# A change to a kernel

A Trainium2 kernel in raw Bass. Each change is traced through the code before it is run; then its result is given, and at the end why.

## The inputs

From the reference program:

~~~python
D_MODEL = 1024
BATCH = 1
SEQ = 256
DEPTH = 2
N_MEM = 256
N_EVEN = (DEPTH + 1) // 2
N_ODD = DEPTH // 2
EPS = 1e-6
ROPE_THETA = 10000.0
GLA_HEADS = 4
GLA_DK = D_MODEL // 16
GLA_DV = D_MODEL // 8
GLA_GATE_RANK = 16
GLA_TAU = 16.0
GLA_CHUNK = 64
SB_HEADS = 8
SB_DH = D_MODEL // 16
SB_Q_BLOCK = 128
MOBA_HEADS = 8
MOBA_DH = D_MODEL // 16
MOBA_BLOCK = 256
MOBA_TOPK = 3
MOBA_Q_BLOCK = 64
RG_WIDTH = D_MODEL // 2
RG_BLOCKS = 8
RG_BDIM = RG_WIDTH // RG_BLOCKS
RG_CONV = 4
RG_C = 8.0
XA_HEADS = 4
XA_DH = D_MODEL // 8
PEER_HEADS = 8
PEER_NKEYS = 128
PEER_N = PEER_NKEYS * PEER_NKEYS
PEER_DQ = D_MODEL // 4
PEER_TOPK = 16
PEER_T_BLOCK = 128
EVEN_WIDTHS = (GLA_HEADS * GLA_DK, GLA_HEADS * GLA_DK, GLA_HEADS * GLA_DV, GLA_HEADS * GLA_DV,
               GLA_GATE_RANK, SB_HEADS * SB_DH, SB_HEADS * SB_DH, SB_HEADS * SB_DH)
EVEN_IN = sum(EVEN_WIDTHS)
EVEN_OUT = GLA_HEADS * GLA_DV + SB_HEADS * SB_DH
ODD_IN = sum(ODD_WIDTHS)
~~~

The reference program's inputs, by name, type and shape:

~~~text
x: float32 [1, 256, 1024]
mem: float32 [1, 256, 1024]
positions: int32 [1, 256]
ev_norm: float32 [1, 1024]
ev_w_in: float32 [1, 1024, 3088]
ev_gla_gate_up: float32 [1, 16, 256]
ev_gla_gate_b: float32 [1, 256]
ev_gla_out_norm: float32 [1, 128]
ev_w_out: float32 [1, 1024, 1024]
od_norm: float32 [1, 1024]
od_w_in: float32 [1, 1024, 2560]
od_q_norm: float32 [1, 64]
od_k_norm: float32 [1, 64]
od_conv_w: float32 [1, 4, 512]
od_conv_b: float32 [1, 512]
od_gate_a_w: float32 [1, 8, 64, 64]
od_gate_a_b: float32 [1, 512]
od_gate_x_w: float32 [1, 8, 64, 64]
od_gate_x_b: float32 [1, 512]
od_lambda: float32 [1, 512]
od_w_out: float32 [1, 1024, 1024]
xa_norm: float32 [2, 1024]
xa_mem_norm: float32 [2, 1024]
xa_wq: float32 [2, 1024, 512]
xa_wkv: float32 [2, 1024, 1024]
xa_q_norm: float32 [2, 128]
xa_k_norm: float32 [2, 128]
xa_wo: float32 [2, 512, 1024]
ffn_norm: float32 [2, 1024]
peer_wq: float32 [2, 1024, 2048]
peer_subkeys: float32 [2, 8, 2, 128, 128]
peer_u: float32 [2, 16384, 1024]
peer_v: float32 [2, 16384, 1024]
~~~

## The kernel

This version passes the check below. Parts that the changes do not touch are left out, as marked.

~~~python
import math
from contextlib import ExitStack
import concourse.bass as bass
import numpy as np
from concourse import mybir
D = 1024
T = 256
M = 256
P = 128
KC = D // P
TT = T // P
LAYERS = 2
BANKS = 8
BANK = 512
EPS = 1e-6
EXP_LN_SET = 6
GLA_H, GLA_DK, GLA_DV, GLA_RANK, GLA_TAU = 4, 64, 128, 16, 16.0
GLA_CHUNK = 64
SB_H, SB_D = 8, 64
MO_H, MO_D = 8, 64
RG_W, RG_CONV, RG_C = 512, 4, 8.0
RG_B = 64
XA_H, XA_D = 4, 128
PE_H, PE_K, PE_KEYS, PE_DQ = 8, 16, 128, 128
EXPERTS = PE_KEYS * PE_KEYS
PAIRS = PE_H * PE_K
EV = dict(gq=0, gk=256, gv=512, gr=1024, gg=1536, sq=1552, sk=2064, sv=2576)
OD = dict(mq=0, mk=512, mv=1024, rx=1536, rg=2048)
RING = 4
BLOCK = 4096
VECS = {}
# ... lines 32 to 38 left out
NVEC = sum(n for _, n in VECS.values())
LEVELS = [P >> i for i in range(8)]
CONSTS = {}
# ... lines 42 to 45 left out
NCONST = sum(n for _, n in CONSTS.values())
G = 8
TURNS = T // G
RECTS = ((0, 1, 16, 0), (1, 3, 8, 16), (4, 4, 4, 40), (8, 8, 1, 56))
CANDS = 64
LATE_EXP = 4
LATE_FLIP = 6
LATE_IN = 8
def constants():
    c = np.zeros((P, NCONST), np.float32)
    def put(name, a):
        at, n = CONSTS[name]
        c[:, at:at + n] = np.asarray(a, np.float32).reshape(P, n)
# ... lines 59 to 76 left out
def picks():
    p, f = np.arange(3 * G)[:, None], np.arange(G * P)[None, :]
    return (p // 3 == f // P).astype(np.dtype("bfloat16"))
def weight_blocks(d):
    def cols(w, at, n=512):
        return w[:, at:at + n].rearrange("(k p) n -> p k n", p=P)
    out = []
    def memory(l):
        out.append((f"xk{l}", cols(d[f"xa_wkv{l}"], 0), f"xk{l}.1"))
        out.append((f"xv{l}", cols(d[f"xa_wkv{l}"], 512), f"xv{l}.1"))
    def rest(l):
        out.append((f"xq{l}", cols(d[f"xa_wq{l}"], 0), f"xq{l}.1"))
        out.append((f"xo{l}", cols(d[f"xa_wo{l}"], 0, 1024), f"xo{l}.3"))
        for b in range(4):
            out.append((f"pq{l}{b}", cols(d[f"peer_wq{l}"], 512 * b), f"pq{l}.{2 * b + 1}"))
        out.append((f"sub{l}", d["subkeys"][l], f"ps{l}.7"))
# ... lines 93 to 107 left out
    def attention(score, flip, mix, heads, per_mix):
        for h in range(heads + 2):
            if h < heads:
                jobs.append(f"{score}{h}")
            if 0 <= h - 1 < heads:
                jobs.append(f"{flip}{h - 1}")
            if h - 2 >= 0 and (h - 2) % per_mix == 0:
                jobs.append(f"{mix}{(h - 2) // per_mix}")
    def memory(l):
        jobs.extend([f"xk{l}.{i}" for i in range(2)] + [f"xkn{l}.{i}" for i in range(2)])
        jobs.extend(f"xv{l}.{i}" for i in range(2))
    def cross(l):
        jobs.append(f"norm_xa{l}")
        jobs.extend([f"xq{l}.{i}" for i in range(2)] + [f"xqn{l}.{i}" for i in range(2)])
        attention(f"xs{l}.", f"xt{l}.", f"xm{l}.", XA_H, 1)
        jobs.extend(f"xo{l}.{i}" for i in range(4))
    def peer(l):
        jobs.append(f"norm_ffn{l}")
        jobs.extend(f"pq{l}.{i}" for i in range(8))
        jobs.extend(f"xr{l}.{i}" for i in range(4))
        jobs.extend(f"ps{l}.{i}" for i in range(8))
        jobs.append(f"pt{l}")
# ... lines 130 to 152 left out
def trunk(nc, d, out_d):
    F, I32, U32, BF = mybir.dt.float32, mybir.dt.int32, mybir.dt.uint32, mybir.dt.bfloat16
    ACT, ALU, AX = mybir.ActivationFunctionType, mybir.AluOpType, mybir.AxisListType
    X = AX.X
    JOB = psum_jobs()
    BLOCKS = weight_blocks(d)
    AT = {name: b for b, (name, _, _) in enumerate(BLOCKS)}
    with ExitStack() as ctx:
        def sb(name, shape, dt=F):
            return ctx.enter_context(nc.sbuf_tensor(name, shape, dt))
        def sem(name):
            return ctx.enter_context(nc.semaphore(name))
# ... lines 165 to 180 left out
        vM = kv[:, 1024:2048].rearrange("p (m n) -> p m n", n=512)
        red = sb("red", [P, T])
        rstd = sb("rstd", [P, T])
        small = sb("small", [P, 256])
        idxT = sb("idxT", [P, T], U32)
# ... lines 186 to 193 left out
        def const(name):
            at, n = CONSTS[name]
            return cst[:, at:at + n]
        def vec(name):
            at, n = VECS[name]
            return vecs[:, at:at + n]
# ... lines 200 to 262 left out
        row_a, row_at, line = sqb[:, 1792:1920], sqb[:, 1920:2048], sqb[:, 1536:1664]
        i16 = rstd[:].bitcast(U32).rearrange("p (c k) -> p c k", k=PE_K)
        eidx, gates = red[:, 0:PAIRS], red[:, PAIRS:2 * PAIRS]
        slot = [arena[:, j * 2 * D:(j + 1) * 2 * D] for j in range(G)]
        x_parts = arena[:, 12288:15360].bitcast(BF).rearrange("p (t c d) -> p t c d", c=3, d=D)
# ... lines 268 to 270 left out
        psum = ctx.enter_context(nc.psum_tensor("psum", [P, BANKS, BANK], F))
# ... lines 272 to 279 left out
        act_chain, dve_chain = sem("act_chain"), sem("dve_chain")
# ... lines 281 to 335 left out
        block = ctx.enter_context(nc.Block())
        def full(eng, name):
            n = JOB[name]
            eng.wait_ge(psum_full[n % BANKS], n // BANKS + 1)
            return psum[:, n % BANKS, :]
        def bank_free(name):
            return psum_free[JOB[name] % BANKS]
        def copied(eng, *names):
            for name in names:
                n = JOB[name]
                eng.wait_ge(psum_free[n % BANKS], n // BANKS + 1)
        def parts(name, n):
            return [f"{name}{i}" for i in range(n)]
        def pairs(ap, n=T):
            return ap[:, 0:2 * n].rearrange("p (a t) -> p a t", t=n)
        NORM = {n: i + 1 for i, n in enumerate(["ev", "mem", "xa0", "ffn0", "od", "xa1", "ffn1"])}
        H = {n: i + 1 for i, n in enumerate(["ev", "xa0", "ffn0", "od", "xa1", "ffn1"])}
        HEAD = {"x0": 0, "m": XA_H, "x1": XA_H + MO_H}
        x_dram = nc.dram_tensor("x_parts", (LAYERS, T * 3, D), BF, kind="Internal").ap()
        def turns(engine, turn, stops=(), done=0):
            if done == 0:
                turn(0, 0)
            for stop, between in (*stops, (TURNS - 2, None)):
                with engine.Fori(done // 2, stop // 2) as n:
                    turn(2 * n + 1, 1)
                    turn(2 * n + 2, 0)
                if between:
                    between()
                done = stop
            turn(TURNS - 1, 1)
        @block.sync
        def _(sp):
# ... lines 368 to 373 left out
            def load(b):
                _, src, _ = BLOCKS[b]
                if b >= RING:
                    full(sp, BLOCKS[b - RING][2])
                dst = ring[:, b % RING, :]
                if len(src.shape) == 3:
                    dst = dst.rearrange("p (k n) -> p k n", n=src.shape[2])
                else:
                    dst = dst[:, 0:src.shape[1]]
                sp.dma_start(dst, src).then_inc(w_loaded[b % RING], 16)
# ... lines 384 to 401 left out
                def fetch(i, odd):
                    if not (isinstance(i, int) and i < 2):
                        sp.wait_ge(spread, G * i + (l * T - G))
                    sp.dma_start(row_turn[:, odd, :], x_dram[l, bass.ds(i * 3 * G, 3 * G), :]).then_inc(row_in[odd], 16)
# ... lines 406 to 410 left out
        def _(pe):
            seen = [0]
            def job(name):
                n = JOB[name]
                assert n == seen[0], (name, n, seen[0])
                seen[0] += 1
                if n >= BANKS:
                    pe.wait_ge(psum_free[n % BANKS], n // BANKS)
                return psum[:, n % BANKS, :], psum_full[n % BANKS]
            def weights(name, shape3=None):
                b = AT[name]
                pe.wait_ge(w_loaded[b % RING], 16 * (b // RING + 1))
                n = shape3 or 512
                return ring[:, b % RING, :].rearrange("p (k n) -> p k n", n=n)
            def mm(out, lhsT, rhs, start=True, stop=True):
                return nc.tensor.matmul(out, lhsT, rhs, start=start, stop=stop)
            def features(name, w, col, rhs, nk=KC):
                o, done = job(name)
                for j in range(2):
                    for k in range(nk):
                        last = mm(o[:, j * T:(j + 1) * T], w[:, k, col + j * P:col + (j + 1) * P],
                                  rhs[:, k, :], k == 0, k == nk - 1)
                last.then_inc(done, 1)
                return last
            def rows(name, w, lhs, tile):
                o, done = job(name)
                for k in range(KC):
                    last = mm(o, lhs[:, k, tile * P:(tile + 1) * P], w[:, k, :], k == 0, k == KC - 1)
                last.then_inc(done, 1)
            def norm(name):
                pe.wait_ge(summed, NORM[name])
                o, done = job(f"norm_{name}")
                mm(o[:, 0:T], ones, red[:]).then_inc(done, 1)
            def memory(l):
                pe.wait_ge(mem_ready, l + 1)
                w = weights(f"xk{l}")
                for i in range(2):
                    features(f"xk{l}.{i}", w, 2 * P * i, mh)
                for i in range(2):
                    pe.wait_ge(k_sq, 4 * l + i + 1)
                    o, done = job(f"xkn{l}.{i}")
                    mm(o, ones, sqb[:, i * 512:(i + 1) * 512]).then_inc(done, 1)
                w = weights(f"xv{l}")
                for i in range(2):
                    rows(f"xv{l}.{i}", w, mh, i)
            def attention(score, flip, mix, heads, per_mix):
                for h in range(heads + 2):
                    if h < heads:
                        score(h)
                    if 0 <= h - 1 < heads:
                        flip(h - 1)
                    if h - 2 >= 0:
                        mix(h - 2)
# ... lines 464 to 474 left out
                def score(h):
                    if h == 0:
                        pe.wait_ge(k_norm, 4 * l + 4)
                    o, done = job(f"xs{l}.{h}")
                    for q in range(TT):
                        last = mm(o[:, q * M:(q + 1) * M], xqT[:, h, q * P:(q + 1) * P], knT[:, h, :])
                    last.then_inc(done, 1)
                def flip(h):
                    pe.wait_ge(probs_norm, at + h + 1)
                    o, done = job(f"xt{l}.{h}")
                    for m in range(2):
                        for q in range(TT):
                            last = nc.tensor.transpose(o[:, m * T + q * P:m * T + (q + 1) * P],
                                                       xp[:, h % 2, q, m * P:(m + 1) * P], ident)
                    last.then_inc(done, 1)
                def mix(h):
                    copied(pe, f"xt{l}.{h}")
                    if h == 0:
                        copied(pe, f"xv{l}.0", f"xv{l}.1")
                    o, done = job(f"xm{l}.{h}")
                    for m in range(2):
                        last = mm(o[:, 0:T], vM[:, m, h * P:(h + 1) * P], xpt[:, h % 2, m, :], m == 0, m == 1)
                    last.then_inc(done, 1)
# ... lines 498 to 502 left out
            def project_out(kind):
                for b in range(2):
                    w = weights(f"{kind}_out{b}")
                    for i in range(2):
                        features(f"{kind}_out{2 * b + i}", w, 2 * P * i, mixT)
# ... lines 508 to 537 left out
                def spread_x(i, j, odd):
                    if j == 0:
                        pe.wait_ge(row_in[odd], 8 * (i + (turn_at + 2 - odd)))
                    if j >= 2 or not isinstance(i, int) or i:
                        pe.wait_ge(dotted, G * i + (at + j - 1))
                    for b in range(2):
                        last = mm(xb[j % 2][:, b * BANK:(b + 1) * BANK], pick[:, j * P:(j + 1) * P],
                                  row_turn[:, odd, b * BANK:(b + 1) * BANK])
                    last.then_inc(spread, 1)
                def turn_back(i):
                    pe.wait_ge(turn_out, i + (turn_at + 1))
                    pe.wait_ge(added, i + (turn_at + 1))
                    pe.sem_inc(turn_seen, 1)
                    for c in range(KC):
                        last = nc.tensor.transpose(po[:, c, :], y_turn[:, c * P:(c + 1) * P], ident[0:G, 0:G])
                    last.then_inc(turned, 1)
# ... lines 554 to 571 left out
                def flip_late():
                    pe.wait_ge(routed, 2 * l + 2)
                    nc.tensor.transpose(late_bank[:, 0:P], eidx, ident)
                    nc.tensor.transpose(late_bank[:, P:2 * P], gates, ident).then_inc(late_flipped, 1)
# ... lines 576 to 614 left out
                    q_, k_ = gqk[:, 0:2], gqk[:, 2:4]
                for par in range(2):
                    r = slice(64 * par, 64 * par + 64)
                    o, done = job(f"lev{li}.{par}")
                    for a in range(2):
                        if li == 0:
                            last = mm(o[:, a * P:(a + 1) * P], k_[r, a, 0:P], q_[r, a, P:T])
                        else:
                            for t in range(TT):
                                c = (2 * a + t) * P
                                last = mm(o[:, c:c + P], k_[r, a, t * P:(t + 1) * P], q_[r, a, t * P:(t + 1) * P])
                    last.then_inc(done, 1)
            pe.wait_ge(scores_in, 1)
            copied(pe, "gv0", "gv1")
            for i in range(2):
                o, done = job(f"glao{i}")
                for j in range(2):
                    h = 2 * i + j
                    a, par = h // 2, h % 2
                    v0, v1 = gv[:, 0, h * P:(h + 1) * P], gv[:, 1, h * P:(h + 1) * P]
                    mm(o[:, j * T:j * T + P], v0, attn[:, par, a, 0, :])
                    mm(o[:, j * T + P:(j + 1) * T], v0, cross01[:, par, a, :], True, False)
                    last = mm(o[:, j * T + P:(j + 1) * T], v1, attn[:, par, a, 1, :], False, True)
                last.then_inc(done, 1)
            for i in range(2):
                copied(pe, f"glao{i}")
                o, done = job(f"glan{i}")
                mm(o, ones, sqb[:, i * 512:(i + 1) * 512]).then_inc(done, 1)
            def sb_score(h):
                r, a = slice(64 * (h % 2), 64 * (h % 2) + 64), h // 2
                if h == 0:
                    copied(pe, "sq0", "sq1", "sk0", "sk1", "sv0", "sv1")
                o, done = job(f"sbz{h}")
                mm(o[:, 0:T], sqk[r, 4 + a, 0:P], sqk[r, a, :])
                mm(o[:, T:T + P], sqk[r, 4 + a, P:T], sqk[r, a, P:T]).then_inc(done, 1)
            def sb_flip(h):
                r, a = slice(64 * (h % 2), 64 * (h % 2) + 64), h // 2
                pe.wait_ge(sb_rem, h + 1)
                rem = sb_log[:, h % 3, :]
                o, done = job(f"sbr{h}")
                mm(o[:, 0:T], const("tri"), rem[:, 0:T], True, False)
                mm(o[:, P:T], ones, rem[:, T:T + P], False, False)
                mm(o[:, 0:T], sqk[r, 4 + a, 0:P], sqk[r, a, :], False, True)
                mm(o[:, T:T + P], const("tri"), rem[:, T:T + P], True, False)
                mm(o[:, T:T + P], sqk[r, 4 + a, P:T], sqk[r, a, P:T], False, True).then_inc(done, 1)
            mix_bank = {}
            def mix64(jobname, h, v, wt):
                if h % 2 == 0:
                    mix_bank["o"] = job(f"{jobname}{h // 2}")
                o, done = mix_bank["o"]
                r = slice(64 * (h % 2), 64 * (h % 2) + 64)
                mm(o[r, 0:T], v[:, 0, h * 64:(h + 1) * 64], wt[:, 0:T], True, False)
                last = mm(o[r, P:T], v[:, 1, h * 64:(h + 1) * 64], wt[:, T:T + P], False, True)
                return last, done
            def sb_mix(h):
                pe.wait_ge(sb_wt, h + 1)
                last, done = mix64("sbo", h, sv, sb_w[:, h % 3, :])
                if h % 2:
                    last.then_inc(done, 1)
                else:
                    last.then_inc(sb_mixed, 1)
            attention(sb_score, sb_flip, sb_mix, SB_H, 2)
            memory(0)
            pe.wait_ge(gla_out, 1)
            copied(pe, *parts("sbo", 4))
            project_out("ev")
            cross(0)
            peer(0)
            norm("od")
            pe.wait_ge(h_ready, H["od"])
            for b, n in enumerate(("mq", "mk")):
                w = weights(f"od_{n}")
                features(f"mqk{2 * b}", w, 0, hT)
                features(f"mqk{2 * b + 1}", w, 256, hT)
            for i in range(4):
                pe.wait_ge(mo_sq, i + 1)
                o, done = job(f"mqkn{i}")
                mm(o, head_ones, sqb[:, i * 512:(i + 1) * 512]).then_inc(done, 1)
            w = weights("od_mv")
            rows("mv0", w, hT, 0)
            rows("mv1", w, hT, 1)
            for n in ("rx", "rg"):
                w = weights(f"od_{n}")
                features(f"{n}0", w, 0, hT)
                features(f"{n}1", w, 256, hT)
            for i in range(4):
                pe.wait_ge(qk_in, i + 1)
                o, done = job(f"rot{i}")
                mm(o, const("rot"), mqk[:, 2 * i:2 * i + 2, :].rearrange("p a t -> p (a t)")).then_inc(done, 1)
            for c in range(4):
                pe.wait_ge(conv_ready, c + 1)
                o, done = job(f"rgate{c}")
                mm(o[:, 0:T], w_rg[:, 0, c, :], xcT[:, c, :])
                mm(o[:, T:2 * T], w_rg[:, 1, c, :], xcT[:, c, :]).then_inc(done, 1)
            def mo_score(h):
                if h == 0:
                    pe.wait_ge(rot_in, 4)
                    copied(pe, "mv0", "mv1")
                r, a = slice(64 * (h % 2), 64 * (h % 2) + 64), h // 2
                o, done = job(f"ms{h}")
                mm(o[:, 0:P], mqkr[r, a, 0:P], mqkr[r, 4 + a, 0:P])
                mm(o[:, P:3 * P], mqkr[r, a, P:T], mqkr[r, 4 + a, :]).then_inc(done, 1)
            def mo_flip(h):
                pe.wait_ge(probs_norm, HEAD["m"] + h + 1)
                o, done = job(f"mt{h}")
                for i in range(3):
                    last = nc.tensor.transpose(o[:, i * P:(i + 1) * P], mp[:, h % 2, i * P:(i + 1) * P], ident)
                last.then_inc(done, 1)
            def mo_mix(h):
                copied(pe, f"mt{h}")
                last, done = mix64("mm", h, mv, mpt[:, h % 2, :])
                if h % 2:
                    last.then_inc(done, 1)
                else:
                    last.then_inc(mo_mixed, 1)
            attention(mo_score, mo_flip, mo_mix, MO_H, 2)
            memory(1)
            pe.wait_ge(mix_dve, 1)
            copied(pe, *parts("mm", 4))
            project_out("od")
            cross(1)
            peer(1)
            assert seen[0] == len(JOB)
        @block.scalar
        def _(act):
            count = [0]
            def link(ins):
                count[0] += 1
                ins.then_inc(act_chain, 1)
                act.wait_ge(act_chain, count[0])
            def fn(out, in_, f, **k):
                return nc.scalar.activation(out, in_, f, **k)
            def exp_and_ln():
                nc.scalar.add_instruction(mybir.InstLoadActFuncSet(
                    name=nc.get_next_instruction_name(), engine=mybir.EngineType.Activation,
                    act_func_set_id=EXP_LN_SET, ins=[], outs=[]))
            def copy_out(name, dst, scale=1.0):
                width = 1
                for n in dst.shape[1:]:
                    width *= n
                o = full(act, name)[0:dst.shape[0], 0:width]
                if len(dst.shape) == 3:
                    o = o.rearrange("p (a t) -> p a t", t=dst.shape[2])
                fn(dst, o, ACT.Copy, scale=scale).then_inc(bank_free(name), 1)
            def square(name, src):
                if NORM[name] > 1:
                    act.wait_ge(summed, NORM[name] - 1)
                fn(sqb[:], src, ACT.Square).then_inc(squared, 1)
            def norm(name):
                o = full(act, f"norm_{name}")
                fn(rstd[:], o[:, 0:T], ACT.Ln, scale=1.0 / D, bias=EPS).then_inc(bank_free(f"norm_{name}"), 1)
                copied(act, f"norm_{name}")
                fn(rstd[:], rstd[:], ACT.Exp, scale=-0.5).then_inc(rstd_ready, 1)
            def project(names, dsts, scales=None):
                for i, (n, x) in enumerate(zip(names, dsts)):
                    copy_out(n, x, (scales or [1.0] * len(names))[i])
            def head_norms(l, kind, src):
                copied(act, f"{kind}{l}.0", f"{kind}{l}.1")
                for i in range(2):
                    fn(sqb[:, i * 512:(i + 1) * 512], src[:, 2 * i:2 * i + 2, :].rearrange("p a t -> p (a t)"),
                       ACT.Square).then_inc(k_sq, 1)
                for i in range(2):
                    o = full(act, f"{kind}n{l}.{i}")
                    r = sqb[:, 1024 + i * 512:1024 + (i + 1) * 512]
                    fn(r, o, ACT.Ln, scale=1.0 / XA_D, bias=EPS).then_inc(bank_free(f"{kind}n{l}.{i}"), 1)
                    copied(act, f"{kind}n{l}.{i}")
                    fn(r, r, ACT.Exp, scale=-0.5).then_inc(k_rstd, 1)
            def memory(l):
                project([f"xk{l}.0", f"xk{l}.1"], [knT[:, 0:2, :], knT[:, 2:4, :]])
                head_norms(l, "xk", knT)
                project([f"xv{l}.0", f"xv{l}.1"], [vM[:, 0, :], vM[:, 1, :]])
            def cross(l):
                copied(act, *parts("ev_out" if l == 0 else "od_out", 4))
                square(f"xa{l}", xT[:].rearrange("p c t -> p (c t)"))
                norm(f"xa{l}")
                project([f"xq{l}.0", f"xq{l}.1"], [xqT[:, 0:2, :], xqT[:, 2:4, :]])
                head_norms(l, "xq", xqT)
                at = HEAD[f"x{l}"]
                def probs_of(h):
                    act.wait_ge(neg_max, at + h + 1)
                    o = full(act, f"xs{l}.{h}")
                    for q in range(TT):
                        ins = fn(xp[:, h % 2, q, :], o[:, q * M:(q + 1) * M], ACT.Exp, scale=XA_D ** -0.5,
                                 bias=small[:, 4 * (h % 2) + q:4 * (h % 2) + q + 1],
                                 accum_out=small[:, 4 * (h % 2) + 2 + q:4 * (h % 2) + 3 + q])
                        if q == 0:
                            link(ins)
                    ins.then_inc(bank_free(f"xs{l}.{h}"), 1)
                for h in range(XA_H + 2):
                    if h < XA_H:
                        probs_of(h)
                    if 0 <= h - 1 < XA_H:
                        copy_out(f"xt{l}.{h - 1}", xpt[:, (h - 1) % 2])
                    if h - 2 >= 0:
                        copy_out(f"xm{l}.{h - 2}", oT[:, h - 2, :])
            def peer(l):
                copied(act, *parts(f"xo{l}.", 4))
                square(f"ffn{l}", xT[:].rearrange("p c t -> p (c t)"))
                norm(f"ffn{l}")
                project([f"pq{l}.{i}" for i in range(8)], [qpT[:, 2 * i:2 * i + 2, :] for i in range(8)])
                for n in range(4):
                    o = full(act, f"xr{l}.{n}")
                    fn(x_rest[:, n, :], o, ACT.Copy).then_inc(bank_free(f"xr{l}.{n}"), 1)
                for g in range(4):
                    copy_out(f"ps{l}.{4 + g}", late[:, g * BANK:(g + 1) * BANK])
                def part(n, c):
                    return x_parts[:, n // 2, c, (n % 2) * BANK:(n % 2 + 1) * BANK]
                for n in range(4):
                    copied(act, f"xr{l}.{n}")
                    fn(part(n, 0), x_rest[:, n, :], ACT.Copy).then_inc(x_hi, 1)
                for n in range(4):
                    act.wait_ge(x_less, 4 * l + n + 1)
                    fn(part(n, 1), x_rest[:, n, :], ACT.Copy).then_inc(x_mid, 1)
                def exponentials(t):
                    act.wait_ge(top_ready, TT * l + t + 1)
                    fn(top, top, ACT.Exp).then_inc(top_exp, 1)
                exponentials(0)
                copied(act, f"pt{l}")
                at, turn_at = l * T, l * TURNS
                def turn(i, odd):
                    for j in range(G):
                        act.wait_ge(dotted, G * i + (at + j + 1))
                        fn(gelus[:, j:j + 1], dots[:, j:j + 1], ACT.Gelu).then_inc(gelu_done, 1)
                        act.wait_ge(gelu_done, G * i + (at + j + 1))
                        act.wait_ge(expert_mm, G * i + (at + j + 1))
                        fn(wts[:, j, j:j + 1], gelus[:, j:j + 1], ACT.Copy,
                           scale=gateT[:, bass.ds(G * i + j, 1)]).then_inc(weighed, 1)
                    act.wait_ge(expert_mm, G * i + (at + 2 * G))
                    if not (isinstance(i, int) and i == 0):
                        act.wait_ge(turned, i + turn_at)
                    fn(y_turn, acc, ACT.Copy).then_inc(turn_out, 1)
                turns(act, turn, [(LATE_EXP, lambda: exponentials(1)),
                                  (LATE_IN + 2, lambda: act.wait_ge(late_in, l + 1))])
            exp_and_ln()
            act.wait_ge(in_x, 16)
            square("ev", xT[:].rearrange("p c t -> p (c t)"))
            act.wait_ge(in_mem, 64)
            square("mem", memT[:].rearrange("p c t -> p (c t)"))
            norm("ev")
            act.wait_ge(h_ready, 1)
            norm("mem")
            act.wait_ge(tables, 1)
            fn(sinT[:], sinT[:], ACT.Sin).then_inc(tables, 1)
            fn(cosT[:], cosT[:], ACT.Sin).then_inc(tables, 1)
            exp_and_ln()
            project(["gq", "gk"], [gqk[:, 0:2, :], gqk[:, 2:4, :]], [GLA_DK ** -0.5, 1.0])
            copy_out("gg", ggT[0:GLA_RANK, :])
            copied(act, "gate")
            link(fn(gl, gy, ACT.Abs))
            link(fn(gl, gl, ACT.Exp, scale=-1.0))
            fn(gl, gl, ACT.Ln, bias=1.0).then_inc(gate_log, 1)
            project(["gv0", "gv1"], [gv[:, 0, :], gv[:, 1, :]])
            project(["sq0", "sq1"], [sqk[:, 0:2, :], sqk[:, 2:4, :]], [SB_D ** -0.5] * 2)
            for li, m in enumerate(LEVELS):
                act.wait_ge(dist_ready, li + 1)
                e = dec[:, li].rearrange("p a (n m) -> p (a n) m", m=2 * m)
                fn(e[:, :, m:], e[:, :, m:], ACT.Exp, scale=1.0 / GLA_TAU).then_inc(decay_ready, 1)
                fn(e[:, :, :m], e[:, :, :m], ACT.Exp, scale=-1.0 / GLA_TAU).then_inc(decay_ready, 1)
            project(["sk0", "sk1"], [sqk[:, 4:6, :], sqk[:, 6:8, :]])
            project(["sv0", "sv1"], [sv[:, 0, :], sv[:, 1, :]])
            project(["gr0", "gr1"], [grT[:, 0:2, :], grT[:, 2:4, :]])
            act.wait_ge(scores_in, 1)
            for i in range(2):
                o = full(act, f"glao{i}")
                link(fn(go[:, 2 * i:2 * i + 2, :], pairs(o), ACT.Copy))
                fn(sqb[:, i * 512:(i + 1) * 512], o, ACT.Square).then_inc(bank_free(f"glao{i}"), 1)
            link(fn(gden, grT, ACT.Exp, scale=-1.0))
            for i in range(2):
                o = full(act, f"glan{i}")
                r = sqb[:, 1024 + i * 512:1024 + (i + 1) * 512]
                fn(r, o, ACT.Ln, scale=1.0 / GLA_DV, bias=EPS).then_inc(bank_free(f"glan{i}"), 1)
                copied(act, f"glan{i}")
                fn(r, r, ACT.Exp, scale=-0.5).then_inc(gla_gate, 1)
            def sb_soften(h):
                o = full(act, f"sbz{h}")[:, 0:3 * P]
                if h >= 3:
                    act.wait_ge(sb_rem, h - 2)
                a = sb_abs[:, h % 3, :]
                link(fn(a, o, ACT.Abs))
                link(fn(a, a, ACT.Exp, scale=-1.0))
                fn(a, a, ACT.Ln, bias=1.0).then_inc(sb_soft, 1)
            def sb_weigh(h):
                o = full(act, f"sbr{h}")[:, 0:3 * P]
                if h >= 3 and (h - 3) % 2 == 0:
                    act.wait_ge(sb_mixed, (h - 3) // 2 + 1)
                fn(sb_w[:, h % 3, :], o, ACT.Exp).then_inc(bank_free(f"sbr{h}"), 1)
            for h in range(SB_H + 2):
                if h < SB_H:
                    sb_soften(h)
                if 0 <= h - 1 < SB_H:
                    sb_weigh(h - 1)
                if h - 2 >= 0 and (h - 2) % 2:
                    copy_out(f"sbo{(h - 2) // 2}", mixT[:, 4 + (h - 2) // 2, :])
            act.wait_ge(gla_out, 1)
            memory(0)
            cross(0)
            peer(0)
            exp_and_ln()
            l1 = small[:, 16:20]
            link(fn(l1, vec("lam"), ACT.Abs))
            link(fn(l1, l1, ACT.Exp, scale=-1.0))
            fn(l1, l1, ACT.Ln, bias=1.0).then_inc(lam_a, 1)
            act.wait_ge(added, TURNS + 1)
            square("od", xT[:].rearrange("p c t -> p (c t)"))
            norm("od")
            act.wait_ge(summed, NORM["od"])
            for i in range(4):
                copy_out(f"mqk{i}", mqk[:, 2 * i:2 * i + 2, :])
                copied(act, f"mqk{i}")
                fn(sqb[:, i * 512:(i + 1) * 512], mqk[:, 2 * i:2 * i + 2, :].rearrange("p a t -> p (a t)"),
                   ACT.Square).then_inc(mo_sq, 1)
            for i in range(4):
                o = full(act, f"mqkn{i}")
                r = sqb[:, i * 512:(i + 1) * 512]
                fn(r, o, ACT.Ln, scale=1.0 / MO_D, bias=EPS).then_inc(bank_free(f"mqkn{i}"), 1)
                copied(act, f"mqkn{i}")
                fn(r, r, ACT.Exp, scale=-0.5).then_inc(mo_rstd, 1)
            project(["mv0", "mv1", "rx0", "rx1", "rg0", "rg1"],
                    [mv[:, 0, :], mv[:, 1, :], rxT[:, 0:2, :], rxT[:, 2:4, :], rgT[:, 0:2, :], rgT[:, 2:4, :]])
            act.wait_ge(lam_b, 1)
            for c in range(4):
                o = full(act, f"rgate{c}")
                for j in range(2):
                    ins = fn(gax[:, c, j, :], o[:, j * T:(j + 1) * T], ACT.Exp, scale=-1.0,
                             bias=small[:, 24 + 4 * j + c:25 + 4 * j + c])
                    if j == 0:
                        link(ins)
                ins.then_inc(bank_free(f"rgate{c}"), 1)
            def mo_probs(h):
                act.wait_ge(neg_max, HEAD["m"] + h + 1)
                s = ms_sb[:, h % 2, :]
                b = 4 * (h % 2)
                link(fn(mp[:, h % 2, 0:P], s[:, 0:P], ACT.Exp, scale=MO_D ** -0.5, bias=small[:, b:b + 1],
                        accum_out=small[:, b + 2:b + 3]))
                fn(mp[:, h % 2, P:3 * P], s[:, P:3 * P], ACT.Exp, scale=MO_D ** -0.5,
                   bias=small[:, b + 1:b + 2], accum_out=small[:, b + 3:b + 4]).then_inc(probs, 1)
            def mo_flipped(h):
                if h >= 2 and h % 2 == 0:
                    act.wait_ge(mo_mixed, h // 2)
                copy_out(f"mt{h}", mpt[:, h % 2, :])
            for h in range(MO_H + 2):
                if h < MO_H:
                    mo_probs(h)
                if 0 <= h - 1 < MO_H:
                    mo_flipped(h - 1)
                if h - 2 >= 0 and (h - 2) % 2:
                    copy_out(f"mm{(h - 2) // 2}", mixT[:, (h - 2) // 2, :])
            act.wait_ge(decay_log, 1)
            link(fn(ra, la, ACT.Exp))
            fn(th, la, ACT.Tanh).then_inc(decay_act, 1)
            act.wait_ge(root_in, 1)
            fn(th, th, ACT.Sqrt).then_inc(root_out, 1)
            fn(rgT, rgT, ACT.Gelu_apprx_tanh).then_inc(rg_gelu, 1)
            exp_and_ln()
            memory(1)
            cross(1)
            peer(1)
        @block.vector
        def _(dve):
            V = nc.vector
            count = [0]
            def step(ins):
                count[0] += 1
                ins.then_inc(dve_chain, 1)
            def settle():
                dve.wait_ge(dve_chain, count[0])
            def link(ins):
                step(ins)
                settle()
            def norm(name, src, gain, dst, ready):
                dve.wait_ge(squared, NORM[name])
                V.tensor_reduce(red[:], sqb[:].rearrange("p (c t) -> p t c", t=T), X, ALU.add).then_inc(summed, 1)
                dve.wait_ge(rstd_ready, NORM[name])
                if name == "mem":
                    link(V.tensor_tensor(dst, src, rstd[:].rearrange("p (a t) -> p a t", a=1).to_broadcast([P, KC, T]), ALU.mult))
                    return
                for c in range(KC):
                    ins = V.scalar_tensor_tensor(dst[:, c, :], src[:, c, :], gain[:, c:c + 1], rstd[:], ALU.mult, ALU.mult)
                    if c < KC - 1:
                        step(ins)
                ins.then_inc(ready, 1)
            def residual(names):
                for i, name in enumerate(names):
                    o = full(dve, name)
                    x2 = xT[:, 2 * i:2 * i + 2, :]
                    V.tensor_tensor(x2, x2, pairs(o), ALU.add).then_inc(bank_free(name), 1)
            def memory(l):
                g = vec(f"xa_mem_norm{l}")
                for c in range(KC):
                    ins = V.tensor_scalar(mh[:, c, :], memT[:, c, :], g[:, c:c + 1], None, ALU.mult)
                    if c < KC - 1:
                        step(ins)
                ins.then_inc(mem_ready, 1)
            def head_norm(l, kind, x_):
                base = 4 * l + (0 if kind == "xk" else 2)
                g = vec(f"xa_{kind[1]}_norm{l}")
                for i in range(2):
                    dve.wait_ge(k_rstd, base + i + 1)
                    v = x_[:, 2 * i:2 * i + 2, :].rearrange("p a t -> p (a t)")
                    V.scalar_tensor_tensor(v, v, g, sqb[:, 1024 + i * 512:1024 + (i + 1) * 512],
                                           ALU.mult, ALU.mult).then_inc(k_norm, 1)
            def cross(l):
                norm(f"xa{l}", xT, vec(f"xa_norm{l}"), hT, h_ready)
                head_norm(l, "xq", xqT)
                at = HEAD[f"x{l}"]
                def maxima(h):
                    o = full(dve, f"xs{l}.{h}")
                    b = 4 * (h % 2)
                    link(V.tensor_reduce(small[:, 8 + b:10 + b], pairs(o, M), X, ALU.max))
                    V.tensor_scalar(small[:, b:b + 2], small[:, 8 + b:10 + b], -(XA_D ** -0.5), None, ALU.mult)\
                        .then_inc(neg_max, 1)
                def divide(h):
                    copied(dve, f"xs{l}.{h}")
                    b = 4 * (h % 2)
                    link(V.reciprocal(small[:, b + 2:b + 4], small[:, b + 2:b + 4]))
                    for q in range(TT):
                        ins = V.tensor_scalar(xp[:, h % 2, q, :], xp[:, h % 2, q, :], small[:, b + 2 + q:b + 3 + q],
                                              None, ALU.mult)
                        if q == 0:
                            step(ins)
                    ins.then_inc(probs_norm, 1)
                for h in range(XA_H + 1):
                    if h < XA_H:
                        maxima(h)
                    if h - 1 >= 0:
                        divide(h - 1)
                residual([f"xo{l}.{i}" for i in range(4)])
            def peer(l):
                norm(f"ffn{l}", xT, vec(f"ffn_norm{l}"), hT, h_ready)
                NEG = -3.0e38
                def best_keys(t, first, n):
                    name = f"ps{l}.{4 * t + first // 4}"
                    o = full(dve, name) if t == 0 else late[:, first // 4 * BANK:(first // 4 + 1) * BANK]
                    if t > 0:
                        copied(dve, name)
                    r = rep[:, first // 4 % 2]
                    halves = range(first, first + n)
                    def src(h):
                        return o[:, h % 4 * P:(h % 4 + 1) * P]
                    for h in halves:
                        step(V.max(s16[:, h, 0:8], src(h)))
                    settle()
                    for h in halves:
                        step(V.max_index(i16[:, h, 0:8], s16[:, h, 0:8], src(h)))
                        ins = V.match_replace(r[:, h % 4, :], s16[:, h, 0:8], src(h), NEG)
                        if t > 0 or h < first + n - 1:
                            step(ins)
                    if t == 0:
                        ins.then_inc(bank_free(name), 1)
                        copied(dve, name)
                    settle()
                    for h in halves:
                        step(V.max(s16[:, h, 8:16], r[:, h % 4, :]))
                    settle()
                    for h in halves:
                        step(V.max_index(i16[:, h, 8:16], s16[:, h, 8:16], r[:, h % 4, :]))
                def candidates():
                    settle()
                    s2 = s16.rearrange("p (h c) k -> p h c k", c=2)
                    for a0, na, nb, at in RECTS:
                        rows_ = s2[:, :, 0, a0:a0 + na].rearrange("p h (k o) -> p h k o", o=1).to_broadcast([P, PE_H, na, nb])
                        cols_ = s2[:, :, 1, 0:nb].rearrange("p h (o k) -> p h o k", o=1).to_broadcast([P, PE_H, na, nb])
                        step(V.tensor_tensor(cand[:, :, at:at + na * nb].rearrange("p h (a b) -> p h a b", b=nb),
                                             rows_, cols_, ALU.add))
                    settle()
                    i2 = i16.rearrange("p (h c) k -> p h c k", c=2)
                    step(V.tensor_scalar(key_table[:, :, 0, :], i2[:, :, 0, :], float(PE_KEYS), float(l * EXPERTS),
                                         ALU.mult, ALU.add))
                    step(V.tensor_copy(key_table[:, :, 1, :], i2[:, :, 1, :]))
                def best_pairs(first, n):
                    heads = range(first, first + n)
                    for h in heads:
                        step(V.max(top[:, h, 0:8], cand[:, h]))
                    settle()
                    for h in heads:
                        step(V.max_index(pos[:, h, 0:8], top[:, h, 0:8], cand[:, h]))
                        step(V.match_replace(crep[:, h], top[:, h, 0:8], cand[:, h], NEG))
                    settle()
                    for h in heads:
                        step(V.max(top[:, h, 8:16], crep[:, h]))
                    settle()
                    for h in heads:
                        step(V.max_index(pos[:, h, 8:16], top[:, h, 8:16], crep[:, h]))
                def ranks():
                    settle()
                    step(V.tensor_copy(small[:, 40:48], top[:, :, 0]))
                    pf = pos.rearrange("p h k -> p (h k)")
                    step(V.tensor_single_scalar(pos8, pf, 3, op=ALU.logical_shift_right))
                    step(V.tensor_single_scalar(pos4, pf, 2, op=ALU.logical_shift_right))
                    settle()
                    V.tensor_tensor(top, top, small[:, 40:48].rearrange("p (h o) -> p h o", o=1).to_broadcast([P, PE_H, PE_K]),
                                    ALU.subtract).then_inc(top_ready, 1)
                    link(V.tensor_scalar(row_a, pos8, -1.0, 0.0, ALU.add, ALU.max))
                    link(V.scalar_tensor_tensor(row_a, pos4, -6.0, row_a, ALU.add, ALU.max))
                    link(V.scalar_tensor_tensor(row_a, pf, -48.0, row_a, ALU.add, ALU.max))
                    step(V.tensor_copy(ab[:, :, 0], row_a))
                    step(V.tensor_scalar(row_at, row_a, 8.0, 8.0, ALU.mult, ALU.add))
                    step(V.tensor_scalar(line, row_a, 4.0, 24.0, ALU.mult, ALU.add))
                    settle()
                    link(V.scalar_tensor_tensor(row_at, row_a, 16.0, row_at, ALU.mult, ALU.min))
                    link(V.scalar_tensor_tensor(line, row_a, 48.0, line, ALU.add, ALU.min))
                    link(V.tensor_tensor(row_at, row_at, line, ALU.min))
                    step(V.tensor_tensor(ab[:, :, 1], pf, row_at, ALU.subtract))
                def chosen(first, n):
                    settle()
                    k0 = 2 * PE_K * first
                    k1 = k0 + 2 * PE_K * n
                    h_ = hot[:, k0:k1]
                    ranks_ = ab.rearrange("p n c -> p (n c)")[:, k0:k1].rearrange("p (n o) -> p n o", o=1)
                    link(V.tensor_tensor(h_, ranks_.to_broadcast([P, k1 - k0, PE_K]),
                                         iota[:].rearrange("p (o k) -> p o k", o=1).to_broadcast([P, k1 - k0, PE_K]),
                                         ALU.is_equal))
                    h4 = h_.rearrange("p (h k c) j -> p h k (c j)", k=PE_K, c=2)
                    keys = key_table[:, first:first + n].rearrange("p h c k -> p h (c k)")\
                        .rearrange("p h (o n) -> p h o n", o=1).to_broadcast([P, n, PE_K, 2 * PE_K])
                    link(V.tensor_tensor(h4, h4, keys, ALU.mult))
                    step(V.tensor_reduce(eidx[:, PE_K * first:PE_K * (first + n)],
                                         h_.rearrange("p (n c) j -> p n (c j)", c=2), X, ALU.add))
                def softmax(t):
                    dve.wait_ge(top_exp, TT * l + t + 1)
                    link(V.tensor_reduce(small[:, 48:56], top, X, ALU.add))
                    link(V.reciprocal(small[:, 56:64], small[:, 48:56]))
                    V.tensor_tensor(gates.rearrange("p (h k) -> p h k", k=PE_K), top,
                                    small[:, 56:64].rearrange("p (h o) -> p h o", o=1).to_broadcast([P, PE_H, PE_K]), ALU.mult)\
                        .then_inc(routed, 1)
# ... lines 1140 to 1158 left out
                softmax(0)
                o = full(dve, f"pt{l}")
                step(V.tensor_copy(idxT[:, 0:P], o[:, 0:P]))
                V.tensor_copy(gateT[:, 0:P], o[:, P:2 * P]).then_inc(bank_free(f"pt{l}"), 1)
                at, turn_at = l * T, l * TURNS
                def add_turn(i):
                    dve.wait_ge(turned, i + (turn_at + 1))
                    xs = xT[:, :, bass.ds(i * G, G)]
                    V.tensor_tensor(xs, xs, po, ALU.add).then_inc(added, 1)
                def turn(i, odd):
                    for j in range(G):
                        dve.wait_ge(gathered[j], 16 * i + 16 * (turn_at + 1))
                        dve.wait_ge(spread, G * i + (at + j + 1))
                        V.tensor_tensor_reduce(out=slot[j][:, 0:D], in0=slot[j][:, 0:D], in1=xb[j % 2], scale=1.0, scalar=0.0,
                                               op0=ALU.mult, op1=ALU.add, accum_out=dots[:, j:j + 1]).then_inc(dotted, 1)
                        dve.wait_ge(dotted, G * i + (at + j + 1))
                        if j == 3 and not (isinstance(i, int) and i == 0):
                            add_turn(i - 1)
                        if isinstance(i, int) and i < LATE_IN and j % 2:
                            route_late((G * i + j) // 2)
# ... lines 1179 to 1197 left out
            norm("mem", memT[:], None, memT[:], None)
            ang, kk = cosT[:], red[:]
            tmp = rstd[:]
            link(V.tensor_copy(ang, sinT[:].bitcast(I32)))
            link(V.tensor_scalar(ang, ang, const("inv_freq"), None, ALU.mult))
# ... lines 1203 to 1213 left out
            V.tensor_scalar(ang, ang, 3.1415925, -3.1415925, ALU.min, ALU.max).then_inc(tables, 1)
            o = full(dve, "gate")
            step(V.tensor_scalar(gy[:, 0, :], o[:, 0:T], vec("gate_b")[:, 0:1], None, ALU.add))
            V.tensor_scalar(gy[:, 1, :], o[:, T:2 * T], vec("gate_b")[:, 1:2], None, ALU.add)\
                .then_inc(bank_free("gate"), 1)
            dve.wait_ge(gate_log, 1)
            link(V.scalar_tensor_tensor(gl, gy, 0.0, gl, ALU.min, ALU.subtract))
            for a in range(2):
                step(V.tensor_tensor_scan(gy[:, a, :], ones_row, gl[:, a, :], 0.0, ALU.mult, ALU.add))
            settle()
            for li, m in enumerate(LEVELS):
                b_ = gy.rearrange("p a (n m) -> p (a n) m", m=2 * m)
                e = dec[:, li].rearrange("p a (n m) -> p (a n) m", m=2 * m)
                V.tensor_tensor(e, b_, b_[:, :, m - 1:m].to_broadcast([P, T // m, 2 * m]), ALU.subtract).then_inc(dist_ready, 1)
            def level_operands(li, m):
# ... lines 1229 to 1240 left out
                step(V.tensor_tensor(qo[:, :, m:], e[:, :, m:], q_[:, :, m:], ALU.mult))
                settle()
                V.tensor_tensor(ko[:, :, :m], e[:, :, :m], k_[:, :, :m], ALU.mult).then_inc(level_in, 1)
                dve.wait_ge(level_in, li + 1)
            def level_scores(li):
                for par in range(2):
                    o = full(dve, f"lev{li}.{par}")
                    if li == 0:
                        ins = V.tensor_copy(cross01[:, par], pairs(o, P))
                    else:
# ... lines 1251 to 1253 left out
                        ins = V.copy_predicated(attn[:, par].rearrange("p a t q -> p (a t) q"), msk,
                                                o.rearrange("p (n q) -> p n q", q=P))
                    ins.then_inc(bank_free(f"lev{li}.{par}"), 1)
                    copied(dve, f"lev{li}.{par}")
            for li, m in enumerate(LEVELS):
# ... lines 1259 to 1264 left out
            def sb_remain(h):
                o = full(dve, f"sbz{h}")[:, 0:3 * P]
                dve.wait_ge(sb_soft, h + 1)
                a, r = sb_abs[:, h % 3, :], sb_log[:, h % 3, :]
                if h >= 3:
                    n = JOB[f"sbr{h - 3}"]
                    dve.wait_ge(psum_full[n % BANKS], n // BANKS + 1)
                V.scalar_tensor_tensor(a, o, 0.0, a, ALU.max, ALU.add).then_inc(bank_free(f"sbz{h}"), 1)
                copied(dve, f"sbz{h}")
                V.scalar_tensor_tensor(r, a, -1.0, const("past"), ALU.mult, ALU.mult).then_inc(sb_rem, 1)
            def sb_mask(h):
                copied(dve, f"sbr{h}")
                w_ = sb_w[:, h % 3, :]
                V.scalar_tensor_tensor(w_, w_, 1.0, const("past"), ALU.min, ALU.mult).then_inc(sb_wt, 1)
# ... lines 1279 to 1323 left out
            for i in range(4):
                o = full(dve, f"rot{i}")
                cb = cosT[:].rearrange("p (o t) -> p o t", o=1).to_broadcast([P, 2, T])
                sn = sinT[:].rearrange("p (o t) -> p o t", o=1).to_broadcast([P, 2, T])
                r = mqkr[:, 2 * i:2 * i + 2, :]
                V.tensor_tensor(r, pairs(o), sn, ALU.mult).then_inc(bank_free(f"rot{i}"), 1)
                copied(dve, f"rot{i}")
                dve.wait_ge(qk_in, 4)
# ... lines 1332 to 1341 left out
            def mo_max(h):
                o = full(dve, f"ms{h}")
                b, s = 4 * (h % 2), ms_sb[:, h % 2, :]
                V.tensor_tensor(s, o[:, 0:3 * P], const("causal"), ALU.add).then_inc(bank_free(f"ms{h}"), 1)
                copied(dve, f"ms{h}")
                step(V.tensor_reduce(small[:, 8 + b:9 + b], s[:, 0:P], X, ALU.max))
                link(V.tensor_reduce(small[:, 9 + b:10 + b], s[:, P:3 * P], X, ALU.max))
                V.tensor_scalar(small[:, b:b + 2], small[:, 8 + b:10 + b], -(MO_D ** -0.5), None, ALU.mult)\
                    .then_inc(neg_max, 1)
            def mo_div(h):
                dve.wait_ge(probs, h + 1)
                b = 4 * (h % 2)
                link(V.reciprocal(small[:, b + 2:b + 4], small[:, b + 2:b + 4]))
                step(V.tensor_scalar(mp[:, h % 2, 0:P], mp[:, h % 2, 0:P], small[:, b + 2:b + 3], None, ALU.mult))
                V.tensor_scalar(mp[:, h % 2, P:3 * P], mp[:, h % 2, P:3 * P], small[:, b + 3:b + 4], None, ALU.mult)\
                    .then_inc(probs_norm, 1)
# ... lines 1358 to 1369 left out
            for c in range(4):
                step(V.tensor_tensor_scan(rden[:, c, :], ra[:, c, :], xcT[:, c, :], 0.0, ALU.mult, ALU.add))
            settle()
            dve.wait_ge(rg_gelu, 1)
            V.tensor_tensor(mixT[:, 4:8, :], rden, rgT, ALU.mult).then_inc(mix_dve, 1)
# ... lines 1375 to 1382 left out
            def take(j, odd):
                nc.gpsimd.indirect_dma_start(slot[j], None, d["experts"],
                                             bass.IndirectOffsetOnAxis(ap=idx_turn[:, odd, j:j + 1], axis=0))\
                    .then_inc(gathered[j], 16)
# ... lines 1387 to 1403 left out
                def turn(i, odd):
                    for j in range(G):
                        pool.wait_ge(expert_mm, G * i + (at + j + 1))
                        pool.sem_inc(slot_taken, 1)
                        take(j, odd)
                def next_indices(i, odd):
                    for j in range(G):
                        pool.wait_ge(gathered[j], 16 * i + 16 * turn_at)
                    nc.gpsimd.tensor_copy(idx_turn[:, odd, :], idxT[:, bass.ds(i * G + G, G)]).then_inc(turn_idx, 1)
                    pool.wait_ge(turn_idx, i + (turn_at + 2))
                def turn_and_next(i, odd):
                    turn(i, odd)
                    next_indices(i, 1 - odd)
# ... lines 1417 to 1424 left out
def kernel(**inputs):
# ... lines 1426 to 1428 left out
    def columns(v, n=P):
        return np.ascontiguousarray(v.reshape(-1, n).T)
    def transposed(x):
        return np.ascontiguousarray(x.T.reshape(-1, P, x.shape[0]).transpose(1, 0, 2))
    vecs = np.zeros((P, NVEC), np.float32)
    def put(name, v):
        at, n = VECS[name]
        vecs[:, at:at + n] = v
# ... lines 1437 to 1474 left out
    d = {n: nc.dram_tensor(f"in_{n}", x.shape, mybir.dt.from_np(x.dtype), kind="ExternalInput").ap()
         for n, x in arrays.items()}
    out_d = nc.dram_tensor("out_0", (P, KC, T), mybir.dt.float32, kind="ExternalOutput").ap()
# ... lines 1478 to 1482 left out
~~~

## The check

Each version is built for the chip and then run in the instruction-level simulator with its race detector on. The run must end, and the outputs must be finite and agree with the reference within bounds. A version can fail by a data race, a semaphore race, a deadlock, NaN or inf, wrong values, a read of memory that it has not written, or a refusal by the build. The simulator fills memory that was never written with NaN and refuses most reads of bytes that still belong to an earlier tile. The race detector takes semaphore waits and drains, with what follows from them, as order. Queue order serves between TensorE's matmuls and transposes, except in the row-tile case below; on another engine it does not order a compute instruction's write after an earlier compute instruction's read, whatever the distance. It also counts as data races, when nothing orders them, two engines on one PSUM bank and 32-partition quadrant, reads included; two matmuls from different row tiles of one tiling mode into one bank and quadrant; and two Pool instructions in which different Q7 cores both read or both write the same 16 partitions, the cores being counted from each operand's start partition. A wait on an engine's compute instruction covers its earlier compute instructions. Most reads of SBUF or PSUM bytes last written under another tensor's name are refused, padding included.

## Change 1, to the kernel above

~~~diff
--- before.py
+++ after.py
@@ -762,8 +762,7 @@
                 fn(sqb[:], src, ACT.Square).then_inc(squared, 1)
             def norm(name):
                 o = full(act, f"norm_{name}")
-                fn(rstd[:], o[:, 0:T], ACT.Ln, scale=1.0 / D, bias=EPS).then_inc(bank_free(f"norm_{name}"), 1)
-                copied(act, f"norm_{name}")
+                link(fn(rstd[:], o[:, 0:T], ACT.Ln, scale=1.0 / D, bias=EPS))
                 fn(rstd[:], rstd[:], ACT.Exp, scale=-0.5).then_inc(rstd_ready, 1)
             def project(names, dsts, scales=None):
                 for i, (n, x) in enumerate(zip(names, dsts)):
@@ -984,7 +983,14 @@
             def norm(name, src, gain, dst, ready):
                 dve.wait_ge(squared, NORM[name])
                 V.tensor_reduce(red[:], sqb[:].rearrange("p (c t) -> p t c", t=T), X, ALU.add).then_inc(summed, 1)
+                o = full(dve, f"norm_{name}")
+                step(V.tensor_scalar(red[:], o[:, 0:T], -0.5 / D, -0.5 * EPS, ALU.mult, ALU.add))
                 dve.wait_ge(rstd_ready, NORM[name])
+                settle()
+                V.tensor_tensor(red[:], red[:], rstd[:], ALU.mult).then_inc(bank_free(f"norm_{name}"), 1)
+                copied(dve, f"norm_{name}")
+                link(V.tensor_tensor(red[:], red[:], rstd[:], ALU.mult))
+                link(V.scalar_tensor_tensor(rstd[:], red[:], 1.5, rstd[:], ALU.add, ALU.mult))
                 if name == "mem":
                     link(V.tensor_tensor(dst, src, rstd[:].rearrange("p (a t) -> p a t", a=1).to_broadcast([P, KC, T]), ALU.mult))
                     return
~~~

### Trace

1. The diff, hunk by hunk.
- Hunk 1, ScalarE `norm`: the `Ln` from PSUM `o[:, 0:T]` into `rstd` now increments `act_chain` through `link`. Its `bank_free(f"norm_{name}")` increment and the `copied(act, ...)` wait are removed.
- Hunk 2, VectorE `norm`: a wait `full(dve, ...)`, a `tensor_scalar` that reads PSUM `o[:, 0:T]` and writes `red`, then three SBUF instructions on `red` and `rstd`. The first of these three carries the `bank_free` increment.

2. Waits removed in hunk 1. `copied(act, ...)` ordered the in-place `Exp` after the `Ln`. `link` does `ins.then_inc(act_chain, 1)` and `act.wait_ge(act_chain, count[0])`, which gives the same order. The bank is still released once per job, now by VectorE, so the `psum_free` counts `n // BANKS` keep their values.

3. Can TensorE reuse the bank before both readers finish? The releasing `tensor_tensor` follows `dve.wait_ge(rstd_ready, NORM[name])`, and the `Exp` that increments `rstd_ready` follows the linked `Ln`. It also follows `settle()`, which covers the VectorE PSUM read. Both readers are complete at release.

4. New write to `red`. TensorE reads `red` in `mm(o[:, 0:T], ones, red[:]).then_inc(done, 1)`, after `pe.wait_ge(summed, ...)`. `full(dve, ...)` waits on that `done`, so the overwrite comes after the matmul's read and after the `tensor_reduce` write. Closed by `full`.

5. Operands. `tensor_scalar` has one PSUM input of [128, 256] fp32 and an SBUF output, which VectorE allows. The other three have two SBUF inputs, `red` and `rstd`, both `[P, T]` from partition 0, so the same quadrant. `rstd` is written by the `Exp` under its own name before `rstd_ready`. No new tensor is allocated.

6. Arithmetic. With S the column sum and v = S/D + EPS, `red` = -0.5·v, then -0.5·v·r, then -0.5·v·r², and `rstd` = (1.5 - 0.5·v·r²)·r. This is one Newton step for v^(-1/2), finite for v ≥ 1e-6. The read-after-write chain is covered by `settle()`, `copied(dve, ...)`, `link`, `link`. Values stay right.

7. Two readers of the norm bank. For "ev", `NORM` = 1, and let n = `JOB["norm_ev"]` (`psum_jobs` is left out, so n is not known).
- TensorE: the matmul increments `psum_full[n % 8]` to `n // 8 + 1`.
- ScalarE: `o = full(act, "norm_ev")`, then `Ln` reads `o[:, 0:T]`, partitions 0 to 127, bytes 0 to 1023 of bank `n % 8`.
- VectorE: `o = full(dve, "norm_ev")`, then `tensor_scalar` reads the same `o[:, 0:T]`.

Does any semaphore order these two reads? VectorE waits before its read on `squared` ≥ 1 and `psum_full`. `squared` reaches 1 at the "ev" `Square`, which precedes the `Ln` on ScalarE and so says nothing of it. The `rstd_ready` wait stands one line after the PSUM read, not before it.

ScalarE waits before its `Ln` on `in_x`, `in_mem`, `summed` ≥ 1 (in `square("mem")`) and `psum_full`. `summed` comes from the `tensor_reduce`, which precedes the VectorE PSUM read. Both engines are released by the same `psum_full` increment, and neither waits on the other's read.

The Trainium skill, "PSUM — Partial Sum Buffer", states that a ScalarE read and a VectorE read on one bank and quadrant collide, and the check counts that pair as a data race, reads included. All four quadrants are shared here.

8. Later norms. For "xa0" (`NORM` = 3), VectorE waits `squared` ≥ 3 and `psum_full`, while ScalarE runs `square`, then `full`, then `Ln`. For "ffn1" (`NORM` = 7) the sequence is identical with 7. In each the `Ln` comes after the `Square` that VectorE waits on, so the unordered pair recurs. The VectorE call for "ev" lies in omitted lines; the printed calls for "mem", `xa{l}` and `ffn{l}` show the fault without it.

9. Deadlock. ScalarE issues `square("mem")` before `norm("ev")`, and that needs only `summed` ≥ 1, which VectorE gives ahead of its new waits. `rstd_ready` ≥ 1 then arrives and VectorE releases the bank. ScalarE's `norm("mem")` overwrites `rstd` after `act.wait_ge(h_ready, 1)`, which follows the new VectorE write to `rstd`. The "mem" `tensor_reduce` into `red` comes after linked steps. No cycle shows in the printed lines.

10. Weighing. The release count, operand legality, `red` ordering and values all hold. The one fault found is the pair of PSUM reads of step 7, which no wait orders on any schedule and which is met at the first norm of the kernel, ahead of any output comparison. The forecast is a data race, reported as a bank conflict between the ScalarE `Ln` and the VectorE `tensor_scalar` on the first norm bank.

Verdict before the run: it fails with a data race (chance of passing: 4 in 100).

### Result

The version failed with a data race.

~~~text
PsumBankConflict: PSUM bank conflict (core 0): Activation READ(psum) and the earlier DVE READ(psum) both use PSUM bank 0, partitions 0-31, and nothing orders them: the earlier instruction is DVE instruction #7 and engine Activation is only synchronized with DVE instructions through #6.
Prior Instruction I-5057 : DVE TensorScalarPtr wait:S[psum_full0]>=1 out=[dt.float32@red_set:[[256, 128], [1, 256]]] in=[dt.float32@psum_set:[[4096, 128], [1, 256]], -0.00048828125, -0.0000005] op0=AluOpType.mult reverse0=False op1=AluOpType.add reverse1=False apply_transpose=False is_tensor_scalar_addr=False is_scalar_tensor_tensor=False is_tensor_tensor_scan=False negate_second_output=False  update:S[dve_chain]++1
Current Instruction I-2958 : ACT Activation wait:S[psum_full0]>=1 out=[dt.float32@rstd_set:[[256, 128], [1, 256]]] in=[dt.float32@psum_set:[[4096, 128], [1, 256]], 0.000001, 0.0009765625, 0] func=ActivationFunctionType.Ln  update:S[act_chain]++1
~~~

## Trying a fix

Step 7 already found this fault. DVE instruction #7 is its `tensor_scalar`, the Activation is its `Ln`; both wait on `psum_full0` ≥ 1 and read bank 0, and Activation is synchronized with DVE only through #6. The repair must put one read behind the other, so `rstd_ready` moves ahead of the DVE read.

~~~diff
--- before.py
+++ after.py
@@ -984,7 +984,7 @@
                 dve.wait_ge(squared, NORM[name])
                 V.tensor_reduce(red[:], sqb[:].rearrange("p (c t) -> p t c", t=T), X, ALU.add).then_inc(summed, 1)
+                dve.wait_ge(rstd_ready, NORM[name])
                 o = full(dve, f"norm_{name}")
                 step(V.tensor_scalar(red[:], o[:, 0:T], -0.5 / D, -0.5 * EPS, ALU.mult, ALU.add))
-                dve.wait_ge(rstd_ready, NORM[name])
                 settle()
                 V.tensor_tensor(red[:], red[:], rstd[:], ALU.mult).then_inc(bank_free(f"norm_{name}"), 1)
~~~

The `Exp` that raises `rstd_ready` follows the linked `Ln`, so each VectorE read of the norm bank now comes after the ScalarE read, for all seven norms. ScalarE needs nothing from the moved instruction before that `Exp`, so no cycle appears. `settle()` still covers the write to `red`, and every semaphore count stays. What remains is a second fault in left-out lines or a shift in values from the Newton step; both look unlikely. Chance of passing: 92 in 100.

The patched version passed the check.

The run confirms that the moved wait ends the conflict and that outputs stay within the bounds; the patched version was not run on a chip. It cures the fault and keeps the change whole. It gives up the overlap of VectorE's `tensor_scalar` with ScalarE's `Ln` and `Exp`; the next VectorE instruction needed `rstd` anyway.

## Why change 1 failed

The deciding rule stands in the check's statement: two engines on one PSUM bank and 32-partition quadrant need an order between them, reads included. Before the change ScalarE alone read the norm's result in its bank, so nothing was needed between readers.

The fault could also show on a chip (not run): the Trainium skill, "PSUM — Partial Sum Buffer", states that overlapping ScalarE and VectorE reads of one bank and quadrant raise `PSUM_COLLISION` and mostly return wrong data.

The trace in hindsight. Step 7 decided it, and step 8 carried it to the later norms.

Step 7 left n unknown because `psum_jobs` is printed only in part. The message gives bank 0 and a wait for 1, so n % 8 = 0 and n // 8 + 1 = 1, hence n = 0, the first PSUM job. That it is "ev" is likely; the message prints no job name. Steps 7 and 9 rested on the omitted VectorE call for "ev"; step 8 noted that the printed calls show the fault without it. The fix's "for all seven norms" likewise rests on the left-out VectorE calls for "ev" and "od" going through the same `norm`.

The patched version keeps the arithmetic of step 6, and its outputs agreed with the reference within the bounds. The trace named no second fault, and the passing run shows none.

To carry over. When a change adds a second engine as reader of one PSUM bank and 32-partition quadrant, check that a semaphore wait or a drain, or what follows from them, orders one read after the other; both waiting on the matmul's completion orders each against TensorE only.
